# A change to a kernel

A Trainium2 kernel in raw Bass. Each change is traced through the code before it is run; then its result is given, and at the end why.

## The inputs

From the reference program:

~~~python
D_MODEL = 1024
BATCH = 1
SEQ = 512
DEPTH = 2
N_EVEN = (DEPTH + 1) // 2
N_ODD = DEPTH // 2
F32 = jnp.float32
NORM_EPS = 1e-6
D_FF = 2816
CONV_WIDTH = 4
LRU_WIDTH = D_MODEL // 2
LRU_BLOCKS = 8
LRU_BLOCK = LRU_WIDTH // LRU_BLOCKS
LRU_C = 8.0
RWKV_WIDTH = D_MODEL // 2
RWKV_HEADS = 8
RWKV_HEAD_DIM = RWKV_WIDTH // RWKV_HEADS
DECAY_RANK = 64
ICLR_RANK = 64
GATE_RANK = 128
RWKV_GN_EPS = 64e-5
SHIFT_WIDTH = 3 * RWKV_WIDTH + DECAY_RANK + ICLR_RANK + GATE_RANK
AB_IN = 2 * LRU_WIDTH + SHIFT_WIDTH
AB_MIX = LRU_WIDTH + RWKV_WIDTH
DN_HEADS = 8
DN_HEAD_DIM = 128
DN_WIDTH = DN_HEADS * DN_HEAD_DIM
DN_CHUNK = 64
C_IN = 4 * DN_WIDTH + 2 * DN_HEADS
kernel_name = 'hybrid_rglru_rwkv7_gdn_macaron'
~~~

The reference program's inputs, by name, type and shape:

~~~text
x: float32 [1, 512, 1024]
ffn_norm: float32 [2, 2, 1024]
ffn_w_gate: float32 [2, 2, 1024, 2816]
ffn_w_up: float32 [2, 2, 1024, 2816]
ffn_w_down: float32 [2, 2, 2816, 1024]
mix_norm: float32 [2, 1024]
final_norm: float32 [1024]
ab_w_in: float32 [1, 1024, 2816]
lru_conv_w: float32 [1, 4, 512]
lru_conv_b: float32 [1, 512]
lru_gate_a_w: float32 [1, 8, 64, 64]
lru_gate_a_b: float32 [1, 512]
lru_gate_x_w: float32 [1, 8, 64, 64]
lru_gate_x_b: float32 [1, 512]
lru_a_param: float32 [1, 512]
rwkv_mu: float32 [1, 1792]
rwkv_w0: float32 [1, 512]
rwkv_w2: float32 [1, 64, 512]
rwkv_a0: float32 [1, 512]
rwkv_a2: float32 [1, 64, 512]
rwkv_g2: float32 [1, 128, 512]
rwkv_k_k: float32 [1, 512]
rwkv_k_a: float32 [1, 512]
rwkv_r_k: float32 [1, 8, 64]
rwkv_ln_w: float32 [1, 512]
rwkv_ln_b: float32 [1, 512]
ab_w_out: float32 [1, 1024, 1024]
c_w_in: float32 [1, 1024, 4112]
dn_conv_w: float32 [1, 4, 3072]
dn_A_log: float32 [1, 8]
dn_dt_bias: float32 [1, 8]
dn_norm: float32 [1, 128]
c_w_out: float32 [1, 1024, 1024]
~~~

## The kernel

This version passes the check below. Parts that the changes do not touch are left out, as marked.

~~~python
from contextlib import ExitStack, contextmanager
import concourse.bass as bass
import numpy as np
from concourse import mybir
ALU = mybir.AluOpType
ACT = mybir.ActivationFunctionType
F32 = mybir.dt.float32
F32R = mybir.dt.float32r
P = 128
SEQ = 512
D_MODEL = 1024
D_FF = 2816
# ... lines 13 to 15 left out
AB_BLOCKS = 22
C_BLOCKS = 32
AB_ORDER = [*range(8), 20, 21, *range(12, 20), *range(8, 12)]
C_ORDER = [b + h for p in range(4) for b in (8, 0, 16) for h in (2 * p, 2 * p + 1)] + list(range(24, 32))
CHUNK = 64
NCHUNK = SEQ // CHUNK
TT = SEQ // P
HEADS = 8
# ... lines 24 to 26 left out
EPS = 1e-6
# ... lines 28 to 43 left out
def constants():
    s, t = np.meshgrid(np.arange(P), np.arange(P), indexing="ij")
    same = s // CHUNK == t // CHUNK
    mats = [s == t, s == s, same]
    pairs = [(s // (2 * m) == t // (2 * m)) & (s // m % 2 == 0) & (t // m % 2 == 1) for m in (1, 2, 4, 8, 16, 32)]
    halves = [m[:, :CHUNK] + m[:, CHUNK:] for m in (s == t, same & (s <= t), same & (s < t), *pairs)]
# ... lines 50 to 55 left out
        self.eng, self.sem, self.base, self.n = eng, sem, 0, 0
# ... lines 57 to 61 left out
    def link(self, ins):
        self.inc(ins)
        self.wait()
class Again:
    def __init__(self, name, sem, base):
        self.name, self.sem, self.base = name, sem, base
    def __call__(self, n):
        return self.sem, self.base + n
def layout(inputs):
    v = {k: np.asarray(a) for k, a in inputs.items()}
    def cols(a):
        return a.reshape(-1, P).transpose(1, 0)
    def blocks(w):
# ... lines 75 to 106 left out
def hybrid_trunk_kernel(nc, x, params, const, w_gate, w_up, w_down, ab_in, ab_out, lru_a, lru_x,
                        rwkv_wa, rwkv_g, c_in, c_tail, c_out, out, plan=("ffn0", "ab", "ffn1", "ffn2", "c", "ffn3")):
    units, base = [], {}
    for phase in plan:
# ... lines 111 to 117 left out
        else:
            first, last, count = (ab_in, ab_out, AB_BLOCKS) if phase == "ab" else (c_in, c_out, C_BLOCKS)
            units += [(first[b], KB * P) for b in range(count)]
# ... lines 121 to 132 left out
    with ExitStack() as ctx:
        arena_words = 53180
        ctx.enter_context(nc.sbuf_tensor("arena", [P, arena_words], F32))
# ... lines 136 to 143 left out
        ACT_AT = H_AT + 2 * KB * SEQ
# ... lines 145 to 164 left out
        def con(name):
            i = CONSTS.index(name) * P
            return CST[:, i:i + P]
        def half(name):
            i = len(CONSTS) * P + HALVES.index(name) * CHUNK
            return CST[:, i:i + CHUNK].unsqueeze(1).to_broadcast([P, NCHUNK, CHUNK])
# ... lines 171 to 177 stand in the diff
        landed = sem("constants_landed")
        x_landed = [sem(f"x_landed{i}") for i in range(KB // 2)]
        w_landed = [sem(f"weights_landed{s}") for s in range(RING)]
        hi_ready = sem("weights_hi_ready")
# ... lines 182 to 193 left out
        block = ctx.enter_context(nc.Block())
# ... lines 195 to 213 left out
        XTF = quad("XTF", ACT_AT + 5 * Q)
# ... lines 215 to 220 left out
        INV = [{k: at(f"{k}{b}", RAW_AT + (5 * b + n) * SEQ, [P, NCHUNK, CHUNK]) for n, k in enumerate(("TT", "TM", "XX", "XT", "IU"))}
# ... lines 222 to 242 left out
        norm_sum_mm, ss_max, inv_norm_ready, bon_in, bon_mm = sem("norm_sum_mm"), sem("ss_max"), sem("inv_norm_ready"), sem("bon_in"), sem("bon_mm")
        bv_ready, fm_ready, tr_mm, tr_read = sem("bv_ready"), sem("fm_ready"), sem("tr_mm"), sem("tr_read")
# ... lines 245 to 257 left out
        def c_unit(name, k, n=TT):
            return at(name, ACT_AT + k * UW_, [P, n, P])
        O = at("O", ACT_AT, [P, HEADS, SEQ])
# ... lines 261 to 264 left out
        CS = []
        for s in range(2):
            k = 20 + 10 * s
            CS.append({
                "DT": c_unit(f"c_DT{s}", k), "ATT": c_unit(f"c_ATT{s}", k + 1),
                "OTOK": c_unit(f"c_OTOK{s}", k + 1),
                "TT": c_unit(f"c_TT{s}", k + 2),
                "UW": at(f"c_UW{s}", ACT_AT + (k + 2) * UW_, [P, TT, 2 * P]),
                "NS": c_unit(f"c_NS{s}", (35, 34)[s], 3),
                "MT": c_unit(f"c_MT{s}", k + 6, 2),
                "RHS": at(f"c_RHS{s}", ACT_AT + (k + 7) * UW_, [P, TT, 2 * P]),
                "KDT": c_unit(f"c_KDT{s}", k + 9),
            })
        def both(name, k):
            return at(name, ACT_AT + k * UW_, [P, NCHUNK, CHUNK])
# ... lines 280 to 285 stand in the diff
        GATE_C = at("GATE_C", TMP_AT, [P, 4, SEQ])
        CT = at("CT", SPARE_AT, [P, KB, 2 * HEADS])
        CTS = at("CTS", SPARE_AT + P, [P, 2, KB, 2 * HEADS], F32R)
        TL = at("TL", SPARE_AT + 3 * P, [P, 20, TT, HEADS])
        SC = at("SC", SPARE_AT, [P, 10, 2, TT])
        TANH = at("TANH", ACC_AT, [P, SEQ])
        TF = at("TF", TMP_AT + 3 * SEQ, [P, SEQ])
        BETA, GSUM = TL[:, 0], TL[:, 17]
        EG, KDEC, CD = TL[:, 4], TL[:, 5], TL[:, 6]
        KSS, LNK, SQK, OSS, OV, RN = (SC[:, k] for k in range(6))
# ... lines 296 to 317 left out
        c_kn, c_qn, c_sqk, c_ov, c_rn = (again(k) for k in ("c_kn", "c_qn", "c_sqk", "c_ov", "c_rn"))
        c_kk_mm, c_row_mm, c_dd, c_dexp, c_erow, c_tt, c_qk_mm, c_att, c_qe = (again(k) for k in (
            "c_kk_mm", "c_row_mm", "c_dd", "c_dexp", "c_erow", "c_tt", "c_qk_mm", "c_att", "c_qe"))
        c_ktr_mm, c_vtr_mm, c_ktok, c_vtok, c_ke, c_kdt, c_v = (again(k) for k in (
            "c_ktr_mm", "c_vtr_mm", "c_ktok", "c_vtok", "c_ke", "c_kdt", "c_v"))
        c_tm, c_xt1, c_x1, c_u_mm, c_iu, c_xx_mm, c_xx, c_xt, c_xt32_mm, c_xt32 = (again(k) for k in (
            "c_tm", "c_xt1", "c_x1", "c_u_mm", "c_iu", "c_xx_mm", "c_xx", "c_xt", "c_xt32_mm", "c_xt32"))
        c_tth, c_xtf_zero = again("c_tth"), again("c_xtf_zero")
        c_u21_mm, c_u21, c_xt64_mm, c_xt64, c_solve_mm, c_uw = (again(k) for k in (
            "c_u21_mm", "c_u21", "c_xt64_mm", "c_xt64", "c_solve_mm", "c_uw"))
        c_mt_mm, c_mt, c_n_mm, c_n, c_qw_mm, c_qw, c_scan_mm, c_state = (again(k) for k in (
            "c_mt_mm", "c_mt", "c_n_mm", "c_n", "c_qw_mm", "c_qw", "c_scan_mm", "c_state"))
        c_out_mm, c_osq, c_otok, c_ot_mm, c_o = (again(k) for k in ("c_out_mm", "c_osq", "c_otok", "c_ot_mm", "c_o"))
        def halves(ap):
            return ap.rearrange("p (t c) -> p t c", c=CHUNK)
        def token_cols(column):
            return column.unsqueeze(2).to_broadcast([P, TT, P])
# ... lines 335 to 338 left out
        def flat(t):
            return t[:, :, :].rearrange("p a b -> p (a b)")
# ... lines 341 to 347 left out
        def _(sp):
            def load(u, slot, src, cols):
                if fits(u - RING + 1):
                    sp.wait_ge(lo_ready, u - RING + 1)
                sp.dma_start(RAW[:, slot, 0:cols], src).then_inc(w_landed[slot], 16)
# ... lines 353 to 358 left out
            for phase in plan:
# ... lines 360 to 373 left out
                else:
                    count = AB_BLOCKS if phase == "ab" else C_BLOCKS
                    for j in range(0 if u0 else 1, count + KB):
                        if phase == "ab" and j == RING:
                            sp.wait_ge(unit_done, u0)
                            for half in range(2):
                                rows = slice(half * CHUNK, (half + 1) * CHUNK)
# ... lines 381 to 397 left out
        def _(pe):
            def unit(bank, c, i, src, rows, first, last, norm=None, ready=None, at_col=0, done=True):
                s = c % SPLIT
                pe.wait_ge(lo_ready, c + 4 * i + 1)
                for j, r in enumerate(rows):
                    cols = slice((at_col + j) * P, (at_col + j + 1) * P)
# ... lines 404 to 451 left out
            def pe_inverse_level(q, l, masked, gy):
# ... lines 453 to 463 left out
                for z in range(2):
# ... lines 465 to 469 left out
                    for r, blk in chunk_blocks():
                        cols = slice(blk * CHUNK, (blk + 1) * CHUNK)
# ... lines 472 to 483 left out
            for phase in plan:
# ... lines 485 to 499 left out
                if phase == "ab":
                    n, u0 = norm_of[phase], base[phase]
                    for t in range(AB_BLOCKS):
# ... lines 503 to 516 left out
                        if t >= AB_BLOCKS - 2:
                            k = t - (AB_BLOCKS - 2)
                            rows = slice(k * CHUNK, (k + 1) * CHUNK)
# ... lines 520 to 532 left out
                    for k, (src, need) in enumerate(((VF, 0), (KH, 3), (PINV, 6))):
# ... lines 534 to 538 left out
                        for j in range(TT):
# ... lines 540 to 543 left out
                            bank = BANK[(4 * k + j) % 2]
                            for r, c in chunk_blocks():
                                cc = slice(c * CHUNK, (c + 1) * CHUNK)
                                tr = pe.matmul(bank[r, cc], src[r, j, cc], con("ident")[r, r], start=True, stop=True)
# ... lines 548 to 578 left out
                    heads_of = [(b, slice(h * CHUNK, (h + 1) * CHUNK)) for b in range(4) for h in range(2)]
# ... lines 580 to 589 left out
                    for c in range(NCHUNK):
# ... lines 591 to 613 left out
                        if c < NCHUNK - 1:
                            for b, r in heads_of:
# ... lines 616 to 619 left out
                    for b in range(4):
                        pe.wait_ge(out_read, b + 1)
                        pe.matmul(BANK[b][:, :], con("ones_half"), YF[:, b, :], start=True, stop=True).then_inc(mean_mm, 1)
                    for b in range(4):
                        pe.wait_ge(out_sq_ready, b + 1)
                        pe.wait_ge(dev_ready, b + 1)
                        pe.matmul(BANK[4 + b][:, :], con("ones_half"), TMPQ[:, b, :], start=True, stop=True).then_inc(out_sq_mm, 1)
# ... lines 627 to 636 left out
                if phase == "c":
                    n, u0 = norm_of[phase], base[phase]
                    dense = iter(range(4 * C_BLOCKS))
                    def slot():
# ... lines 641 to 643 left out
                        unit(BANK[t % 2], u0 + t, 0, H_PARTS, (2 * k, 2 * k + 1), k == 0, k == 3, norm=n if t == 0 else None,
                             at_col=2 * k, done=k == 3)
# ... lines 646 to 653 left out
                    def tail_token_major():
                        pe.wait_ge(*tf_ready(1))
                        for j in range(TT):
                            tr = pe.transpose(BANK[7][:, j * 16:(j + 1) * 16], TF[0:2 * HEADS, j * P:(j + 1) * P],
                                              con("ident")[0:2 * HEADS, 0:2 * HEADS])
                        tr.then_inc(c_tail_mm.sem, 1)
                    def decay_sums():
                        pe.wait_ge(*c_decay(1))
                        flat_g = TL[:, 3].rearrange("p t h -> p (t h)")
                        pe.matmul(BANK[7][:, 128:160], con("causal"), flat_g, start=True, stop=True)
                        pe.matmul(BANK[7][:, 192:224], con("ones"), flat_g, start=True, stop=True).then_inc(gcum_mm.sem, 1)
# ... lines 665 to 675 stand in the diff
                        if p:
                            pe.wait_ge(*c_qw(2 * p - 1))
                        for s in range(2):
                            pe.wait_ge(*c_qsq(2 * p + s + 1))
                            for j in range(TT):
                                k = 4 * s + j
                                mm = pe.matmul(banks(0)[1][:, k:k + 1], QSQ[s][:, j * P:(j + 1) * P], con("ones")[:, 0:1],
                                               start=True, stop=True)
# ... lines 684 to 695 stand in the diff
                        cols = [slice(j * P, (j + 1) * P) for j in range(TT)]
                        for s in range(2):
                            b0, b1, b2 = banks(s)
                            pe.wait_ge(*c_silu(6 * p + s + 1))
                            pe.wait_ge(*c_qn(p + 1))
                            for c in cols:
# ... lines 702 to 704 left out
                        for s in range(2):
                            b0, b1, b2 = banks(s)
# ... lines 707 to 709 left out
                            for j, c in enumerate(cols):
                                mm = pe.matmul(b2[:, c], GSUM[:, j, h:h + 1].to_broadcast([P, P]), con("ident"), start=True, stop=True)
# ... lines 712 to 714 left out
                        for s in range(2):
                            b0, b1, b2 = banks(s)
                            pe.wait_ge(*c_dd(2 * p + s + 1))
                            pe.wait_ge(*c_erow(2 * p + s + 1))
                            for c in cols:
                                tr = pe.transpose(b2[:, c], K[s][:, c], con("ident"))
                            tr.then_inc(c_ktr_mm.sem, 1)
                        slot()
                        slot()
                        slot()
                        def query_products():
# ... lines 726 to 731 stand in the diff
                                mm.then_inc(c_qk_mm.sem, 1)
                        def values_turned():
                            for s in range(2):
                                b2 = banks(s)[2]
                                pe.wait_ge(*c_att(2 * p + s + 1))
                                pe.wait_ge(*c_silu(6 * p + 4 + s + 1))
# ... lines 738 to 752 stand in the diff
                                heads_back(p - 1)
                            if l == 1:
                                query_products()
# ... lines 756 to 778 stand in the diff
                            key_norms(p + 1)
                        slot()
# ... lines 781 to 788 stand in the diff
                        for s in range(2):
# ... lines 790 to 797 stand in the diff
                                if j % 2:
                                    mm.then_inc(c_solve_mm.sem, 1)
                        slot()
                        slot()
                        for s in range(2):
# ... lines 803 to 808 stand in the diff
                            mm.then_inc(c_mt_mm.sem, 1)
                            for j in range(3):
                                mm = pe.matmul(b0[:, cols[j]], CS[s]["KDT"][:, j, :], CS[s]["UW"][:, j, 0:P], start=True, stop=True)
                            mm.then_inc(c_n_mm.sem, 1)
                            for j in (1, 2, 3):
                                mm = pe.matmul(b1[:, cols[j - 1]], w[:, j, :], CS[s]["ATT"][:, j, :], start=True, stop=True)
                            mm.then_inc(c_qw_mm.sem, 1)
                        slot()
                        for k in range(2):
                            for s in range(2):
                                b0, b1, b2 = banks(s)
# ... lines 820 to 824 left out
                                pe.matmul(b2[:, cols[2 + k]], CS[s]["MT"][:, k, :], CS[s]["NS"][:, k, :],
                                          start=True, stop=True).then_inc(c_scan_mm.sem, 1)
                            slot()
                        for s in range(2):
                            b0, b1, b2 = banks(s)
                            pe.wait_ge(*c_state(4 * p + 2 + s + 1))
                            pe.wait_ge(*c_qw(2 * p + s + 1))
                            for j, c in enumerate(cols):
                                mm = pe.matmul(b0[:, c], CS[s]["ATT"][:, j, :], CS[s]["UW"][:, j, 0:P], start=True, stop=j == 0)
                                if j:
                                    mm = pe.matmul(b0[:, c], QQ[s][:, c], CS[s]["NS"][:, j - 1, :], start=False, stop=True)
# ... lines 836 to 856 left out
                    def mixed_rows(m, rows):
                        if m < 2 and rows[0] == 0:
# ... lines 859 to 872 left out
        def _(act):
            def split_hi(c, i):
                cols = units[c][1]
# ... lines 876 to 878 left out
                act.activation(WS[:, 0, c % SPLIT, 0:cols], RAW[:, c % RING, 0:cols], ACT.Copy).then_inc(hi_ready, 1)
# ... lines 880 to 904 left out
            def act_inverse(q):
                for l in range(5):
                    for z in range(2):
                        act.wait_ge(xx_mm[z], 5 * q + l + 1)
                        dst, bank = (INV[z]["XX"][:, :, :], BANK[4 * z]) if l < 4 else (XTF[:, 2 * q + z, :].rearrange("p (t c) -> p t c", c=CHUNK), BANK[4 * z + 1])
# ... lines 910 to 920 left out
            for phase in plan:
# ... lines 922 to 959 left out
                if phase == "ab":
# ... lines 961 to 1029 left out
                    for c in range(NCHUNK):
                        act.wait_ge(solve_mm, c + 1)
                        act.activation(GT[:, :, c * CHUNK:(c + 1) * CHUNK], BANK[2][:, 0:4 * CHUNK].rearrange("p (b v) -> p b v", v=CHUNK),
                                       ACT.Copy).then_inc(solve_read, 1)
                    act.wait_ge(out_mm, 4)
                    split_hi(u0 + AB_BLOCKS, 0)
                    act.activation(MIX_HI[:, 0:4, :], YA[:, :, :], ACT.Copy).then_inc(ya_hi, 1)
# ... lines 1037 to 1044 left out
                    act.activation(TMPQ[:, :, :], TMPQ[:, :, :], ACT.Exp, scale=-0.5).then_inc(decay_ready, 1)
                    for b in range(4):
                        act.wait_ge(mixed_ready, b + 1)
                        act.activation(MIX_HI[:, 4 + b, :], YF[:, b, :], ACT.Copy).then_inc(mixed_hi, 1)
                if phase == "c":
# ... lines 1050 to 1053 left out
                    def piece():
# ... lines 1055 to 1058 left out
                        if k == 1 and 0 <= t < 24:
# ... lines 1060 to 1063 left out
                            act.activation(c_place(t)[:, :], PAD[:, t % 2, 3:3 + SEQ], ACT.Copy,
                                           scale=par("dn_conv_w", 72 + C_ORDER[t])).then_inc(c_tap.sem, 1)
                        u = t - 1
                        if k == 2 and 0 <= u < C_BLOCKS:
# ... lines 1068 to 1070 left out
                            act.activation(TANH[:, :], c_place(u)[:, :] if u < 24 else c_place(u), ACT.Tanh,
                                           scale=0.5).then_inc(c_tanh.sem, 1)
                        v = t - 2
                        if k == 3 and 0 <= v < 24 and v % 6 < 4:
# ... lines 1075 to 1078 left out
                            act.activation((KSQ, QSQ)[kind][s][:, :], c_place(v)[:, :], ACT.Square).then_inc((c_ksq, c_qsq)[kind].sem, 1)
# ... lines 1080 to 1084 left out
                    def mixed_hi_copy(h):
                        act.wait_ge(*c_gated(h + 1))
                        act.activation(C_HI[:, h, :], O[:, h, :], ACT.Copy).then_inc(c_hi.sem, 1)
                    lo, hi = slice(0, CHUNK), slice(CHUNK, P)
                    def roots(p):
                        if p < 4:
                            act.wait_ge(*c_kn(p + 1))
                            step.inc(act.activation(LNK, KSS, ACT.Ln))
# ... lines 1093 to 1096 left out
                        if p < 4:
                            act.activation(SQK, LNK, ACT.Exp, scale=0.5, bias=float(np.log(0.5))).then_inc(c_sqk.sem, 1)
                        if p:
                            act.activation(RN, RN, ACT.Exp, scale=-0.5).then_inc(c_rn.sem, 1)
# ... lines 1101 to 1107 stand in the diff
                        roots(p)
                        piece()
                        for s in range(2):
                            b0, b1, b2 = banks(s)
                            act.wait_ge(*c_dd(2 * p + s + 1))
                            act.activation(CS[s]["DT"][:, :, :], CS[s]["DT"][:, :, :], ACT.Exp).then_inc(c_dexp.sem, 1)
                            act.activation(O[:, 2 * p + s, :], b2[:, :], ACT.Exp).then_inc(c_erow.sem, 1)
                        piece()
                        for s in range(2):
                            act.wait_ge(*c_tt(2 * p + s + 1))
                            for r in (lo, hi):
                                act.activation(C_TTH[r, TT * s:TT * (s + 1), :], CS[s]["TT"][r, :, r], ACT.Copy).then_inc(c_tth.sem, 1)
                        piece()
                        for s in range(2):
                            b0, b1, b2 = banks(s)
                            act.wait_ge(*c_ktr_mm(2 * p + s + 1))
                            act.activation(CS[s]["KDT"][:, :, :], quarters(b2[:, :]), ACT.Copy).then_inc(c_ktok.sem, 1)
# ... lines 1125 to 1131 stand in the diff
                                for s in range(2):
# ... lines 1133 to 1152 stand in the diff
                            for k in range(2):
                                act.wait_ge(*c_solve_mm(4 * p + 2 * s + k + 1))
                                for j in (2 * k, 2 * k + 1):
                                    ins = act.activation(CS[s]["UW"][:, j, :], (b0, b1)[k][:, j % 2 * 2 * P:(j % 2 + 1) * 2 * P],
                                                         ACT.Copy, scale=BR2[p % 2][:, s, j:j + 1])
                                ins.then_inc(c_uw.sem, 1)
# ... lines 1159 to 1161 left out
                        for s in range(2):
                            b0, b1, b2 = banks(s)
                            act.wait_ge(*c_n_mm(2 * p + s + 1))
                            act.activation(CS[s]["NS"][:, :, :], b0[:, 0:3 * P].rearrange("p (t c) -> p t c", t=3),
                                           ACT.Copy).then_inc(c_n.sem, 1)
# ... lines 1167 to 1169 left out
                        for s in range(2):
                            b0, b1, b2 = banks(s)
                            act.wait_ge(*c_out_mm(2 * p + s + 1))
                            for j in range(TT):
                                ins = act.activation(OSQ[s][:, j, :], b0[:, j * P:(j + 1) * P], ACT.Square,
                                                     accum_out=OSS[:, s, j:j + 1])
                            ins.then_inc(c_osq.sem, 1)
                        piece()
                    act.wait_ge(*c_tail_landed(16))
                    act.activation(CTS[:, 0, :, :], CT[:, :, :], ACT.Copy).then_inc(c_tail_hi.sem, 1)
                    for g in range(32):
                        piece()
                        if g == 18:
                            act.wait_ge(*tail_scaled(2))
                            step.link(act.activation(TL[:, 5], TL[:, 4], ACT.Abs))
                            act.activation(TL[:, 6], TL[:, 5], ACT.Exp, scale=-1.0).then_inc(al_act.sem, 1)
# ... lines 1186 to 1211 left out
        def _(pool):
            def residual(n, i, j):
# ... lines 1214 to 1218 left out
                pool.tensor_tensor(ACC[:, :], ACC[:, :], US[:, j, :], ALU.add).then_inc(acc_ready[j], 1)
# ... lines 1220 to 1290 left out
        def _(vec):
            def split_lo(c, i):
                cols = units[c][1]
# ... lines 1294 to 1361 left out
            for phase in plan:
# ... lines 1363 to 1590 left out
                if phase == "c":
# ... lines 1592 to 1597 left out
                    vec.tensor_tensor(CTS[:, 1, :, :], CT[:, :, :], CTS[:, 0, :, :].bitcast(F32), ALU.subtract).then_inc(c_tail_lo.sem, 1)
                    def tail():
# ... lines 1600 to 1605 left out
                        vec.tensor_tensor(TL[:, 4], TL[:, 11], PRM[:, db:db + HEADS].unsqueeze(1).to_broadcast([P, TT, HEADS]),
                                          ALU.add).then_inc(tail_scaled.sem, 1)
# ... lines 1608 to 1620 left out
                        step.link(vec.tensor_tensor(TL[:, 15], TL[:, 15], TL[:, 16], ALU.add))
                        vec.wait_ge(*al_act(2))
                        vec.scalar_tensor_tensor(TL[:, 3], TL[:, 15], -1.0, TL[:, 9, 0:1, :].to_broadcast([P, TT, HEADS]),
                                                 ALU.mult, ALU.mult).then_inc(c_decay.sem, 1)
                    pieces = iter(range(4 * C_BLOCKS + 8))
                    def gate(h):
                        vec.wait_ge(*c_silu(24 + h + 1))
                        vec.wait_ge(*c_o(h + 1))
                        vec.scalar_tensor_tensor(O[:, h, :], O[:, h, :], 0.5, GATE_C[:, h % 4, :], ALU.mult, ALU.mult).then_inc(c_gated.sem, 1)
                    def mixed_rest(h):
                        vec.wait_ge(*c_hi(h + 1))
                        vec.tensor_tensor(C_LO[:, h, :], O[:, h, :], C_HI[:, h, :].bitcast(F32), ALU.subtract).then_inc(c_lo.sem, 1)
                    def piece():
# ... lines 1634 to 1645 left out
                        if k == 2 and dst is not None:
                            vec.wait_ge(*c_z(t + 1))
                            vec.wait_ge(*c_tap(t + 1))
                            for r in (2, 1):
                                step.wait()
                                step.inc(vec.scalar_tensor_tensor(dst[:, :], pad[:, r:r + SEQ], par("dn_conv_w", 24 * r + C_ORDER[t]),
                                                                  dst[:, :], ALU.mult, ALU.add))
                        if k == 2 and 0 <= t - 26 < 6:
                            gate(t - 26)
                        if k == 3 and dst is not None:
                            step.wait()
                            vec.scalar_tensor_tensor(dst[:, :], pad[:, 0:SEQ], par("dn_conv_w", C_ORDER[t]), dst[:, :],
                                                     ALU.mult, ALU.add).then_inc(c_conv.sem, 1)
                        u = t - 1
                        if k == 3 and 0 <= u < C_BLOCKS:
                            x_ = KQV[u // 6 % 2][u % 6 // 2][u % 2][:, :] if u < 24 else GATE_C[:, u % 4, :]
                            vec.wait_ge(*c_tanh(u + 1))
                            vec.scalar_tensor_tensor(x_, TANH[:, :], 1.0, x_, ALU.add, ALU.mult).then_inc(c_silu.sem, 1)
                    def banks(s):
                        return BANK[2 + 3 * s:5 + 3 * s]
                    def key_norms(p):
# ... lines 1667 to 1673 stand in the diff
                                          ALU.mult).then_inc(c_kn.sem, 1)
                    def heads_of(bank):
                        return bank[:, 0:2 * TT].rearrange("p (s t) -> p s t", s=2)
                    def query_norms(p):
                        vec.wait_ge(*c_qn_mm(2 * p + 2))
                        vec.tensor_scalar(QN[p % 2], heads_of(banks(0)[1]), 4 * EPS, P * EPS, ALU.add, ALU.mult).then_inc(c_qn.sem, 1)
                    def out_sums(p):
# ... lines 1681 to 1684 left out
                        vec.wait_ge(*c_qn(p + 1))
                        vec.scalar_tensor_tensor(OV, OSS, 1.0 / P, QN[p % 2], ALU.mult, ALU.add).then_inc(c_ov.sem, 1)
                    def heads_scaled(p):
                        vec.wait_ge(*c_rn(p + 1))
# ... lines 1689 to 1694 stand in the diff
                        K, QQ, V = KQV[p % 2]
                        cols = [slice(j * P, (j + 1) * P) for j in range(TT)]
                        if p:
                            out_sums(p - 1)
                        piece()
                        for s in range(2):
                            b0, b1, b2 = banks(s)
                            h = 2 * p + s
                            vec.wait_ge(*c_row_mm(2 * p + s + 1))
                            for j, c in enumerate(cols):
                                ins = vec.scalar_tensor_tensor(CS[s]["DT"][:, j, :], b2[:, c], GSUM[:, j, h:h + 1], con("future"),
                                                               ALU.subtract, ALU.min)
                            ins.then_inc(c_dd.sem, 1)
                        vec.wait_ge(*c_kn(p + 1))
                        for s in range(2):
                            b0, b1, b2 = banks(s)
                            vec.wait_ge(*c_dexp(2 * p + s + 1))
                            vec.wait_ge(*c_kk_mm(2 * p + s + 1))
                            for j, c in enumerate(cols):
                                ins = vec.scalar_tensor_tensor(CS[s]["TT"][:, j, :], b1[:, c], BR2[p % 2][:, s, j:j + 1],
                                                               CS[s]["DT"][:, j, :], ALU.mult, ALU.mult)
                            ins.then_inc(c_tt.sem, 1)
# ... lines 1717 to 1719 left out
                        vec.tensor_tensor(C_XT[:, :, :], half("ident"), C_TM[:, :, :], ALU.subtract).then_inc(c_xt1.sem, 1)
                        vec.wait_ge(*c_xt1(p + 1))
                        turn(C_XX, C_XT).then_inc(c_x1.sem, 1)
# ... lines 1723 to 1727 left out
                        def query_decays():
                            for s in range(2):
# ... lines 1730 to 1732 left out
                                vec.tensor_tensor(CS[s]["ATT"][:, :, :], quarters(banks(s)[2][:, :]), CS[s]["DT"][:, :, :],
                                                  ALU.mult).then_inc(c_att.sem, 1)
                        def query_scaled(s):
                            vec.wait_ge(*c_erow(2 * p + s + 1))
                            vec.wait_ge(*c_qsq(2 * p + s + 1))
                            vec.tensor_tensor(QQ[s][:, :], QQ[s][:, :], O[:, 2 * p + s, :], ALU.mult).then_inc(c_qe.sem, 1)
# ... lines 1739 to 1751 stand in the diff
                        if p < 3:
                            key_norms(p + 1)
                        piece()
# ... lines 1755 to 1757 left out
                        for s in range(2):
                            b0, b1, b2 = banks(s)
                            h = 2 * p + s
                            vec.wait_ge(*c_mt_mm(2 * p + s + 1))
                            for k in range(2):
                                ins = vec.scalar_tensor_tensor(CS[s]["MT"][:, k, :], con("ident"), CD[:, k + 1, h:h + 1], b2[:, cols[k]],
                                                               ALU.mult, ALU.subtract)
                            ins.then_inc(c_mt.sem, 1)
                            vec.wait_ge(*c_qw_mm(2 * p + s + 1))
                            vec.wait_ge(*c_qe(2 * p + s + 1))
                            vec.tensor_tensor(QQ[s][:, P:SEQ], QQ[s][:, P:SEQ], b1[:, 0:3 * P], ALU.subtract).then_inc(c_qw.sem, 1)
                        piece()
                        for k in range(2):
                            for s in range(2):
                                b0, b1, b2 = banks(s)
                                vec.wait_ge(*c_n(2 * p + s + 1))
                                vec.wait_ge(*c_scan_mm(4 * p + 2 * k + s + 1))
                                vec.tensor_tensor(CS[s]["NS"][:, k + 1, :], CS[s]["NS"][:, k + 1, :], b2[:, cols[2 + k]],
                                                  ALU.add).then_inc(c_state.sem, 1)
# ... lines 1777 to 1780 left out
                    for g in range(32):
# ... lines 1782 to 1788 left out
                        if g == 29:
                            vec.wait_ge(*gcum_mm(1))
                            vec.tensor_copy(GSUM, BANK[7][:, 128:160].rearrange("p (t h) -> p t h", t=TT)).then_inc(gtok_ready.sem, 1)
                            vec.tensor_copy(TL[:, 19], BANK[7][:, 192:224].rearrange("p (t h) -> p t h", t=TT)).then_inc(gtok_ready.sem, 1)
                            vec.wait_ge(*gtok_ready(2))
                            vec.tensor_tensor(TL[:, 18], TL[:, 19], GSUM, ALU.subtract).then_inc(gtok_ready.sem, 1)
# ... lines 1795 to 1841 left out
~~~

## The check

Each version is built for the chip and then run in the instruction-level simulator with its race detector on. The run must end, and the outputs must be finite and agree with the reference within bounds. A version can fail by a data race, a semaphore race, a deadlock, NaN or inf, wrong values, a read of memory that it has not written, or a refusal by the build. The simulator fills memory that was never written with NaN and refuses most reads of bytes that still belong to an earlier tile.

## Change 1, to the kernel above

~~~diff
--- before.py
+++ after.py
@@ -171,7 +171,8 @@
         def par(name, i=0):
             c = PARAMS[name][0] + i
             return PRM[:, c:c + 1]
-        BANK = [ctx.enter_context(nc.psum_tensor(f"bank{i}", [P, SEQ], F32)) for i in range(8)]
+        PS = ctx.enter_context(nc.psum_tensor("banks", [P, 8, SEQ], F32))
+        BANK = [PS[:, i, :] for i in range(8)]
         GATE, UP, DOWN, SQ = BANK[0:2], BANK[2:4], BANK[4:6], BANK[6]
         def sem(name):
             return ctx.enter_context(nc.semaphore(name))
@@ -280,6 +281,17 @@
         C_TM, C_XT, C_IU, C_U21, C_TTH, C_XX = (both("c_TM", 23), both("c_XT", 33), both("c_IU", 26), both("c_U21", 26),
                                                 both("c_TTH", 34), both("c_XX", 35))
         XTF_C = at("c_XTF", ACT_AT + 24 * UW_, [P, 2 * TT, P])
+        HALF_BANK = TT * CHUNK
+        def two_banks(first, rows=slice(0, P), upper=False):
+            return PS[rows, first:first + 2, HALF_BANK * upper:HALF_BANK * (upper + 1)].rearrange("p b (e c) -> p b e c", c=CHUNK)
+        IDENT_BY_HEAD = half("ident").rearrange("p (b e) c -> p b e c", b=2)
+        def by_head(t, rows=slice(0, P), cols=slice(0, CHUNK)):
+            return t[rows, :, cols].rearrange("p (b e) c -> p b e c", b=2)
+        def crossed(r):
+            return slice(P - r.stop, P - r.start)
+        def head_block(first, rows, e, upper=False):
+            at_col = HALF_BANK * upper + e % TT * CHUNK
+            return PS[rows, first + e // TT, at_col:at_col + CHUNK]
         KSQ = [at(f"KSQ{s}", ACT_AT + (40 + s) * UW_, [P, SEQ]) for s in range(2)]
         QSQ = [at(f"QSQ{s}", ACT_AT + (42 + s) * UW_, [P, SEQ]) for s in range(2)]
         OSQ = [at(f"OSQ{s}", ACT_AT + (20 + 10 * s) * UW_, [P, TT, P]) for s in range(2)]
@@ -665,11 +677,13 @@
                     def banks(s):
                         return BANK[2 + 3 * s:5 + 3 * s]
                     def key_norms(p):
+                        if p:
+                            pe.wait_ge(*c_vtok(2 * p))
                         for s in range(2):
                             pe.wait_ge(*c_ksq(2 * p + s + 1))
                             for j in range(TT):
                                 k = 4 * s + j
-                                mm = pe.matmul(banks(1)[0][:, k:k + 1], KSQ[s][:, j * P:(j + 1) * P], con("ones")[:, 0:1],
+                                mm = pe.matmul(banks(1)[2 if p else 0][:, k:k + 1], KSQ[s][:, j * P:(j + 1) * P], con("ones")[:, 0:1],
                                                start=True, stop=True)
                             mm.then_inc(c_kn_mm.sem, 1)
                     def query_norms(p):
@@ -684,12 +698,13 @@
                             mm.then_inc(c_qn_mm.sem, 1)
                     lo, hi = slice(0, CHUNK), slice(CHUNK, P)
                     blocks = [(r, e, slice(e * CHUNK, (e + 1) * CHUNK)) for e in range(NCHUNK) for r in (lo, hi)]
+                    crossing = [(r, crossed(r) if e >= TT else r, e) for k in range(TT) for e in (k, TT + k) for r in (lo, hi)]
                     def heads_back(p):
                         for s in range(2):
-                            b0 = banks(s)[0]
+                            b2 = banks(s)[2]
                             pe.wait_ge(*c_otok(2 * p + s + 1))
                             for j in range(TT):
-                                tr = pe.transpose(b0[:, j * P:(j + 1) * P], CS[s]["OTOK"][:, j, :], con("ident"))
+                                tr = pe.transpose(b2[:, j * P:(j + 1) * P], CS[s]["OTOK"][:, j, :], con("ident"))
                             tr.then_inc(c_ot_mm.sem, 1)
                     def core(p):
                         K, QQ, V = KQV[p % 2]
@@ -726,6 +741,8 @@
                             for s in range(2):
                                 b2 = banks(s)[2]
                                 pe.wait_ge(*c_ktok(2 * p + s + 1))
+                                if p:
+                                    pe.wait_ge(*c_o(2 * (p - 1) + s + 1))
                                 pe.wait_ge(*c_silu(6 * p + 2 + s + 1))
                                 for c in cols:
                                     mm = pe.matmul(b2[:, c], K[s][:, c], QQ[s][:, c], start=True, stop=True)
@@ -738,15 +755,17 @@
                                 for c in cols:
                                     tr = pe.transpose(b2[:, c], V[s][:, c], con("ident"))
                                 tr.then_inc(c_vtr_mm.sem, 1)
-                        u_bank, x_bank, t_bank = banks(0)[1], banks(1)[1], banks(0)[0]
+                        u_bank, x_bank = banks(0)[1], banks(1)[1]
                         for l in range(5):
                             pe.wait_ge(*c_tm(6 * p + l + 2))
                             if l == 0:
                                 pe.wait_ge(*c_x1(p + 1))
+                                for r, e, c in blocks:
+                                    mm = pe.matmul(u_bank[r, c], C_TM[r, e, :], C_XX[r, e, :], start=True, stop=True)
                             else:
                                 pe.wait_ge(*c_xx(5 * p + l))
-                            for r, e, c in blocks:
-                                mm = pe.matmul(u_bank[r, c], C_TM[r, e, :], C_XX[r, e, :], start=True, stop=True)
+                                for r, f, e in crossing:
+                                    mm = pe.matmul(head_block(2, f, e), C_TM[r, e, :], C_XX[r, e, :], start=True, stop=True)
                             mm.then_inc(c_u_mm.sem, 1)
                             slot()
                             if l == 0 and p:
@@ -756,23 +775,24 @@
                             if l == 2:
                                 values_turned()
                             pe.wait_ge(*c_iu(5 * p + l + 1))
-                            if l:
+                            if l == 0:
+                                for r, e, c in blocks:
+                                    mm = pe.matmul(x_bank[r, c], C_XT[r, e, :], C_IU[r, e, :], start=True, stop=True)
+                            else:
                                 pe.wait_ge(*c_xt(4 * p + l))
-                            for r, e, c in blocks:
-                                mm = pe.matmul(x_bank[r, c], C_XT[r, e, :], C_IU[r, e, :], start=True, stop=True)
+                                for r, f, e in crossing:
+                                    mm = pe.matmul(head_block(5, r, e), C_XT[f, e, :], C_IU[f, e, :], start=True, stop=True)
                             mm.then_inc(c_xx_mm.sem, 1)
                             if l == 4:
-                                if p:
-                                    pe.wait_ge(*c_o(2 * p))
-                                for r, e, c in blocks:
-                                    mm = pe.matmul(t_bank[r, c], C_IU[r, e, :], C_XT[r, e, :], start=True, stop=True)
+                                for r, f, e in crossing:
+                                    mm = pe.matmul(head_block(2, r, e, upper=True), C_IU[f, e, :], C_XT[f, e, :], start=True, stop=True)
                                 mm.then_inc(c_xt32_mm.sem, 1)
                             slot()
                         pe.wait_ge(*c_xx(5 * p + 5))
                         for s in range(2):
                             for j in range(TT):
                                 e = TT * s + j
-                                mm = pe.matmul(u_bank[hi, e * CHUNK:(e + 1) * CHUNK], CS[s]["TT"][lo, j, hi], C_XX[lo, e, :],
+                                mm = pe.matmul(head_block(5, hi, e, upper=True), CS[s]["TT"][lo, j, hi], C_XX[lo, e, :],
                                                start=True, stop=True)
                         mm.then_inc(c_u21_mm.sem, 1)
                         if p < 3:
@@ -781,8 +801,7 @@
                         pe.wait_ge(*c_u21(p + 1))
                         pe.wait_ge(*c_xt32(2 * p + 2))
                         for e in range(NCHUNK):
-                            mm = pe.matmul(x_bank[lo, e * CHUNK:(e + 1) * CHUNK], C_U21[hi, e, :], XTF_C[hi, e, hi],
-                                           start=True, stop=True)
+                            mm = pe.matmul(head_block(5, lo, e), C_U21[hi, e, :], XTF_C[hi, e, hi], start=True, stop=True)
                         mm.then_inc(c_xt64_mm.sem, 1)
                         slot()
                         pe.wait_ge(*c_xt64(p + 1))
@@ -790,8 +809,6 @@
                             b0, b1, b2 = banks(s)
                             pe.wait_ge(*c_ke(2 * p + s + 1))
                             pe.wait_ge(*c_v(2 * p + s + 1))
-                            if s == 1 and p < 3:
-                                pe.wait_ge(*c_kn(p + 2))
                             for j in range(TT):
                                 mm = pe.matmul((b0, b1)[j // 2][:, j % 2 * 2 * P:(j % 2 + 1) * 2 * P], XTF_C[:, TT * s + j, :],
                                                CS[s]["RHS"][:, j, :], start=True, stop=True)
@@ -803,6 +820,8 @@
                             b0, b1, b2 = banks(s)
                             pe.wait_ge(*c_uw(4 * p + 2 * s + 2))
                             pe.wait_ge(*c_kdt(2 * p + s + 1))
+                            if s == 1 and p < 3:
+                                pe.wait_ge(*c_kn(p + 2))
                             w = CS[s]["UW"][:, :, P:2 * P]
                             for j in (1, 2):
                                 mm = pe.matmul(b2[:, cols[j - 1]], w[:, j, :], CS[s]["KDT"][:, j, :], start=True, stop=True)
@@ -1101,7 +1120,7 @@
                     def heads_back(p):
                         for s in range(2):
                             act.wait_ge(*c_ot_mm(2 * p + s + 1))
-                            act.activation(O[:, 2 * p + s, :], banks(s)[0][:, :], ACT.Copy, scale=par("dn_norm")).then_inc(c_o.sem, 1)
+                            act.activation(O[:, 2 * p + s, :], banks(s)[2][:, :], ACT.Copy, scale=par("dn_norm")).then_inc(c_o.sem, 1)
                     def banks(s):
                         return BANK[2 + 3 * s:5 + 3 * s]
                     def core(p):
@@ -1125,7 +1144,7 @@
                         piece()
                         piece()
                         piece()
-                        u_bank, x_bank, t_bank = banks(0)[1], banks(1)[1], banks(0)[0]
+                        x_bank = banks(1)[1]
                         for l in range(5):
                             piece()
                             if l == 2:
@@ -1133,20 +1152,23 @@
                                     act.wait_ge(*c_vtr_mm(2 * p + s + 1))
                                     act.activation(CS[s]["RHS"][:, :, 0:P], quarters(banks(s)[2][:, :]), ACT.Copy).then_inc(c_vtok.sem, 1)
                             act.wait_ge(*c_xx_mm(5 * p + l + 1))
-                            act.activation(C_XX[:, :, :], halves(x_bank[:, :]), ACT.Copy).then_inc(c_xx.sem, 1)
+                            if l == 0:
+                                act.activation(C_XX[:, :, :], halves(x_bank[:, :]), ACT.Copy).then_inc(c_xx.sem, 1)
+                            else:
+                                act.activation(by_head(C_XX), two_banks(5), ACT.Copy).then_inc(c_xx.sem, 1)
                             if l == 0 and p:
                                 heads_back(p - 1)
                             if l == 4:
                                 act.wait_ge(*c_xt32_mm(p + 1))
                                 act.wait_ge(*c_xtf_zero(1))
                                 for r in (hi, lo):
-                                    act.activation(XTF_C[r, :, r], halves(t_bank[r, :]), ACT.Copy).then_inc(c_xt32.sem, 1)
+                                    act.activation(by_head(XTF_C, r, r), two_banks(2, r, upper=True), ACT.Copy).then_inc(c_xt32.sem, 1)
                             piece()
                         act.wait_ge(*c_u21_mm(p + 1))
-                        act.activation(C_U21[hi, :, :], halves(u_bank[hi, :]), ACT.Copy, scale=-1.0).then_inc(c_u21.sem, 1)
+                        act.activation(by_head(C_U21, hi), two_banks(5, hi, upper=True), ACT.Copy, scale=-1.0).then_inc(c_u21.sem, 1)
                         piece()
                         act.wait_ge(*c_xt64_mm(p + 1))
-                        act.activation(XTF_C[lo, :, hi], halves(x_bank[lo, :]), ACT.Copy).then_inc(c_xt64.sem, 1)
+                        act.activation(by_head(XTF_C, lo, hi), two_banks(5, lo), ACT.Copy).then_inc(c_xt64.sem, 1)
                         piece()
                         for s in range(2):
                             b0, b1, b2 = banks(s)
@@ -1667,7 +1689,7 @@
                         if p:
                             vec.wait_ge(*c_sqk(p))
                         vec.wait_ge(*c_kn_mm(2 * p + 2))
-                        step.link(vec.tensor_scalar(KSS, heads_of(banks(1)[0]), 4 * EPS, None, ALU.add))
+                        step.link(vec.tensor_scalar(KSS, heads_of(banks(1)[2 if p else 0]), 4 * EPS, None, ALU.add))
                         step.link(vec.reciprocal(BR2[p % 2], KSS))
                         vec.wait_ge(*beta_ready(1))
                         vec.tensor_tensor(BR2[p % 2], BR2[p % 2], BETA[:, :, 2 * p:2 * p + 2].rearrange("p t s -> p s t"),
@@ -1689,6 +1711,12 @@
                         for s in range(2):
                             vec.tensor_tensor(CS[s]["OTOK"][:, :, :], quarters(banks(s)[0][:, :]), token_cols(RN[:, s, :]),
                                               ALU.mult).then_inc(c_otok.sem, 1)
+                    def turn_crossed():
+                        same, other = slice(0, HALF_BANK), slice(HALF_BANK, SEQ)
+                        vec.transpose(flat(C_XT)[:, same], flat(C_XX)[:, same])
+                        for r in (slice(0, CHUNK), slice(CHUNK, P)):
+                            ins = vec.transpose(flat(C_XT)[crossed(r), other], flat(C_XX)[r, other])
+                        ins.then_inc(c_xt.sem, 1)
                     def turn(dst, src):
                         return vec.transpose(flat(dst), flat(src))
                     def core(p):
@@ -1739,13 +1767,16 @@
                         u_bank = banks(0)[1]
                         for l in range(5):
                             vec.wait_ge(*c_u_mm(5 * p + l + 1))
-                            vec.tensor_tensor(C_IU[:, :, :], half("ident"), halves(u_bank[:, :]), ALU.subtract).then_inc(c_iu.sem, 1)
+                            if l == 0:
+                                vec.tensor_tensor(C_IU[:, :, :], half("ident"), halves(u_bank[:, :]), ALU.subtract).then_inc(c_iu.sem, 1)
+                            else:
+                                vec.tensor_tensor(by_head(C_IU), IDENT_BY_HEAD, two_banks(2), ALU.subtract).then_inc(c_iu.sem, 1)
                             if l == 1:
                                 query_decays()
                             piece()
                             if l < 4:
                                 vec.wait_ge(*c_xx(5 * p + l + 1))
-                                turn(C_XT, C_XX).then_inc(c_xt.sem, 1)
+                                turn_crossed()
                             if l in (3, 4):
                                 query_scaled(l - 3)
                             piece()
~~~

### Trace

1. The diff in its order.
- PSUM becomes one tensor `PS`, with `BANK[i] = PS[:, i, :]`.
- New helpers: `two_banks`, `by_head`, `crossed`, `head_block`, `IDENT_BY_HEAD`.
- PE `key_norms`: for p > 0, moves from bank 5 to bank 7 and waits `c_vtok(2p)`.
- `crossing` is a new matmul order.
- PE `heads_back`: b0 (banks 2, 5) becomes b2 (banks 4, 7).
- `query_products`: adds a `c_o` wait.
- Levels l >= 1: u goes to banks 2/3 and x to banks 5/6; the t product goes to the upper halves of 2/3; u21 to upper 5/6; xt64 to lower 5/6. The `c_o(2 * p)` wait at l == 4 goes away.
- The `c_kn(p + 2)` wait moves from the solve to the MT products.
- ACT and DVE reads follow, and `turn_crossed` replaces `turn` in the loop.

2. Helpers. `banks(0)` is banks 2, 3, 4 and `banks(1)` is 5, 6, 7. `crossed(slice(0,64))` is 64:128, and `crossed(slice(64,128))` is 0:64. `two_banks(2)` is banks 2 and 3, columns 0:256, as b, e, c with steps 512, 64, 1. Blocks e = 0 to 3 fall in bank 2 and e = 4 to 7 in bank 3, which is what `head_block(2, f, e)` writes. Three free dimensions fit the 3-D patterns of a two-tensor VectorE instruction. That instruction has one PSUM input, the identity being in SBUF. Splitting the broadcast dimension of `half("ident")` leaves steps 0, 0, 1. These operands are legal.

3. Does the crossed layout give the same algebra? At l=0 everything is natural, through banks 3 and 6. Then `turn_crossed` puts XT of e=4 to 7 in the opposite rows. At l=1, e=0: TM[lo], XX[lo] go to bank 2 rows lo. For e=4: TM[lo], XX[lo] go to bank 3 rows hi, so IU[hi, 4] holds the lo block. The x product for r=lo, e=4 takes XT[hi], IU[hi] into bank 6 rows lo, natural again. At l=4 the t product takes IU[f], XT[f] to rows r, upper half, natural. XTF, U21 and xt64 then use natural rows. Values agree.

4. Do row tiles meet in one bank and quadrant? Bank 3 takes row tile lo into partitions 64:128 and hi into 0:64; bank 2 takes lo into lo, hi into hi. In x and t, each bank-quadrant again has one row tile. u21 sends row tile lo to bank 5 rows hi, after `c_xx(5p+5)`. The PSUM page of the Trainium skill makes two row tiles of one tiling mode into one bank and quadrant at the same time a collision; none is formed here.

5. Level hand-offs. u at l=1 overwrites bank 3 after `c_iu(5p+1)`; x at l=1 overwrites bank 6 after `c_xx(5p+1)`. Later u products follow the previous `c_iu`. t writes after `c_iu(5p+5)`. u21 follows `c_xx(5p+5)`, xt64 follows `c_u21`, and the solve follows `c_xt64` and `c_xt32(2p+2)`. The three transposes write C_XT after `c_xx`, which follows completion of the PE product that read it; the last one increments. From l=1 on, ACT overwrites C_XX only after an x product that waited for `c_xt`. These close.

6. Old contents of banks 2 and 5 before l=1. For p > 0 they hold head outputs of p-1, read by DVE into OTOK. PE `heads_back(p-1)` at l=0 waits `c_otok` for both heads before l=1. The removed `c_o(2 * p)` protected transposes that no longer live in bank 2. For p=0, bank 5 holds key norms, read before `c_kn(1)`, on which the TT chain rests. Closed.

7. Key norms in bank 7. `key_norms(1)` waits `c_vtok(2)`, so ACT has read both value transposes. DVE reads bank 7 and raises `c_kn(2)`, and the MT products for s=1 wait for `c_kn(p + 2)`. Solve uses banks 5 and 6, so moving the wait is sound.

8. Now `heads_back` in b2. For p=1, PE runs: K transposes into `b2[:, c]`, `c_ktr_mm`, three slots, the l=0 u product, a slot, then `heads_back(0)`, which transposes into banks 4 and 7. ACT reads the same banks in `act.activation(CS[s]["KDT"][:, :, :], quarters(b2[:, :]), ACT.Copy).then_inc(c_ktok.sem, 1)`. Does PE wait for that read first? `c_ktok(2p+s+1)` is waited only in `query_products`, at l=1, after `heads_back`. The new `c_o` wait there protects the other direction only.

9. Could another wait imply it? PE passes `c_tm(6p+2)`, `c_x1(p+1)` and `c_otok(2(p-1)+s+1)`. `c_x1` comes from DVE's C_XT, whose last ACT input is `c_tth`; on ACT the `c_tth` copies and a piece stand before the `c_ktok` copies. `c_otok` needs `c_rn(p)`, raised by ACT in `roots(p)`, still earlier in core p. Neither orders PE after the `c_ktok` read.

10. Could the slots imply it? A core holds about 24 pieces and a dense unit is 4. Each unit alternates banks 0 and 1, so it needs the evacuation of the unit two back. By the seventh slot of the core that reaches back to about ACT's first piece, before the third piece that precedes the KDT copies. DVE's printed piece waits on `c_tap` and `c_tanh` reach ACT's second and third pieces, also before them. The slot wait lines, the call site of `heads_scaled` and lines 1723 to 1727 are left out; an ordering could hide there, but nothing printed shows one.

11. The consequence. In core p=1, PE may write banks 4 and 7 while ACT reads K's transposes from the same bytes. The PSUM page says TensorE writing and ScalarE reading one bank and quadrant together is an error. Before the change, `heads_back` went to banks 2 and 5, so this pair did not exist.

12. Deadlock check. `heads_back` at l=0 on PE needs OTOK, and ACT's `heads_back` comes after its l=0 XX copy, which needs the l=0 x product, issued by PE after `heads_back`. `query_products` then waits `c_o` at l=1. No cycle appears.

13. Weighing: layout, row tiles, level hand-offs and key norms hold. The open place is `heads_back(p-1)` writing b2 without `c_ktok(2p+s+1)`, from p=1 on. The forecast is an unordered PSUM write against ACT's read, with the remaining doubt in the omitted DVE and slot waits.

Verdict before the run: it fails with a data race (chance of passing: 36 in 100).

### Result

The version failed with a data race.

~~~text
PsumBankConflict: PSUM bank conflict (core 0): PE WRITE(banks) and the earlier Activation READ(banks) both use PSUM bank 4, partitions 0-31, and nothing orders them: the earlier instruction is Activation instruction #649 and engine PE is only synchronized with Activation instructions through #648.
Prior Instruction I-9400 : ACT Activation wait:S[bon_mm]>=7 out=[dt.float32@c_KDT0_140_set:[[512, 128], [1, 512]]] in=[dt.float32@banks_set+2048:[[4096, 128], [1, 512]], 0, 1, 0] func=ActivationFunctionType.Copy  update:S[fm_ready]++1
Current Instruction I-5891 :  PE Matmult wait:S[c_otok]>=1 out=[dt.float32@banks_set+2048:[[4096, 128], [1, 128]]] in=[dt.float32@CST_59_set:[[2496, 128], [1, 128]], dt.float32@c_OTOK0_134_set:[[512, 128], [1, 128]]] start_tensor_calc=True stop_tensor_calc=True is_transpose=True tile_size=(128, 128) tile_position=(0, 0) 
~~~

## Trying a fix

Step 8 found it: Activation #649, the c_KDT0 copy from bank 4, is the read before c_ktok; the PE transpose of c_OTOK0 waits only c_otok, reaching #648. PE needs c_ktok(2 * p + 2) before heads_back(p - 1), covering bank 7 too; the call after core 3 has no such count.

~~~diff
--- before.py
+++ after.py
@@ -770,4 +770,5 @@
                             slot()
                             if l == 0 and p:
+                                pe.wait_ge(*c_ktok(2 * p + 2))
                                 heads_back(p - 1)
                             if l == 1:
~~~

Both KDT copies of core p then end before PE writes banks 4 and 7. They need only c_ktr_mm, raised earlier on PE, and stand before ACT's first wait on c_xx_mm, so no cycle is visible. c_ktok reaches 2 * p + 2 there, and its next increment belongs to the following core. What remains is a second conflict among the moved banks that the first stop hid, or a left-out use of them; the printed hand-offs all close. Chance of passing: 84 in 100.

The patched version passed the check.

The pass confirms that the added wait closes the reported conflict and shows no hidden second one; the patched version was not run on a chip. It cures the fault. Head 0's transposes now also wait for bank 7's copy, an overlap given up; per-head waits in `heads_back` would keep it, if they are skipped in a call that no later core follows. "They need only c_ktr_mm" omits ACT's earlier waits, such as `c_tt`, and its pieces. The call after core 3 stands in left-out lines, so that remark is a guess.

## Why change 1 failed

The PSUM page of the Trainium skill makes a TensorE write during a ScalarE read of one bank and quadrant a collision, with wrong data. Before the change `heads_back` wrote `banks(s)[0]`, so the wait in `query_products` came early enough. On a chip an overlap could do harm, and K's transpose could also be overwritten before it is read; not run.

The trace in hindsight. The forecast was right. Step 8 decided it: `c_ktok` "is waited only in `query_products`, at l=1, after `heads_back`", which holds for the printed PE lines. Step 9 followed the other waits correctly.

Step 4 is incomplete in "u21 sends row tile lo to bank 5 rows hi": `head_block(5, hi, e, upper=True)` reaches bank 6 for e = 4 to 7; its conclusion stands. Step 10 rested on left-out slot and piece lines, and its "about ACT's first piece" is a guess.

The failing run settles step 10's doubt: no hidden slot or DVE wait ordered the pair. The patched version's pass agrees with steps 3 to 7 and 12 in the simulator.

To carry over. When a PE write moves to another PSUM bank, find the earlier accesses of the other engines to the same bank and quadrants, and check that each is ordered before the new write, by a wait there or through other waits; a wait later in the same phase does not do it.
